# A change to a kernel

A Trainium2 kernel in raw Bass. Each change is traced through the code before it is run; then its result is given, and at the end why.

## The inputs

From the reference program:

~~~python
D_MODEL = 1024
BATCH = 1
SEQ = 512
DEPTH = 1
CHUNK = 64
Q_BLOCK = 128
D_FF = 2816
EPS = 1e-6
GLA_HEADS = 4
GLA_DK = 48
GLA_DV = 96
GLA_RANK = 16
GLA_GATE_NORM = 16.0
DIFF_HEADS = 4
DIFF_DQK = 48
DIFF_DV = 96
CONV_DIM = 256
CONV_WIDTH = 3
NUM_BUCKETS = 32
MAX_DISTANCE = 128
GLA_WIDTH = GLA_HEADS * GLA_DV
DIFF_WIDTH = DIFF_HEADS * DIFF_DV
MIX_WIDTH = GLA_WIDTH + DIFF_WIDTH + CONV_DIM
IN_SPLITS = (GLA_HEADS * GLA_DK, GLA_HEADS * GLA_DK, GLA_WIDTH, GLA_RANK, GLA_WIDTH,
             DIFF_HEADS * 2 * DIFF_DQK, DIFF_HEADS * 2 * DIFF_DQK, DIFF_WIDTH,
             CONV_DIM, CONV_DIM, CONV_DIM)
N_IN = 3088
kernel_name = "hybrid_gla_diffattn_shortconv_macaron"
_drawn_inputs = setup_inputs
def setup_inputs(seed: int = 0) -> dict:
    key = jax.random.key(seed)
    ks = jax.random.split(key, 32)
    f32 = jnp.float32
    def nrm(i, shape, scale):
        return jax.random.normal(ks[i], shape, f32) * scale
    def gain(i, shape):
        return 1.0 + 0.02 * jax.random.normal(ks[i], shape, f32)
    L = DEPTH
    return {
        "x": nrm(0, (BATCH, SEQ, D_MODEL), 1.0),
        "ffn1_norm": gain(1, (L, D_MODEL)),
        "ffn1_gate": nrm(2, (L, D_MODEL, D_FF), D_MODEL ** -0.5),
        "ffn1_up": nrm(3, (L, D_MODEL, D_FF), D_MODEL ** -0.5),
        "ffn1_down": nrm(4, (L, D_FF, D_MODEL), D_FF ** -0.5),
        "mix_norm": gain(5, (L, D_MODEL)),
        "w_in": nrm(6, (L, D_MODEL, N_IN), D_MODEL ** -0.5),
        "gla_gk_up": nrm(7, (L, GLA_RANK, GLA_HEADS * GLA_DK), GLA_RANK ** -0.5),
        "gla_gk_bias": nrm(8, (L, GLA_HEADS * GLA_DK), 0.1),
        "gla_norm": gain(9, (L, GLA_DV)),
        "diff_lambda_q1": nrm(10, (L, DIFF_DQK), 0.1),
        "diff_lambda_k1": nrm(11, (L, DIFF_DQK), 0.1),
        "diff_lambda_q2": nrm(12, (L, DIFF_DQK), 0.1),
        "diff_lambda_k2": nrm(13, (L, DIFF_DQK), 0.1),
        "diff_subln": gain(14, (L, DIFF_DV)),
        "rel_bias": nrm(15, (NUM_BUCKETS, DIFF_HEADS), 0.5),
        "conv_w": nrm(16, (L, CONV_WIDTH, CONV_DIM), CONV_WIDTH ** -0.5),
        "w_out": nrm(17, (L, MIX_WIDTH, D_MODEL), MIX_WIDTH ** -0.5),
        "ffn2_norm": gain(18, (L, D_MODEL)),
        "ffn2_gate": nrm(19, (L, D_MODEL, D_FF), D_MODEL ** -0.5),
        "ffn2_up": nrm(20, (L, D_MODEL, D_FF), D_MODEL ** -0.5),
        "ffn2_down": nrm(21, (L, D_FF, D_MODEL), D_FF ** -0.5),
        "final_norm": gain(22, (D_MODEL,)),
    }
def setup_inputs(seed=0):
    import zlib
    import numpy as np
    out = dict(_drawn_inputs(seed))
    spreads = {}
    factors = {'ffn1_norm': 4.591,
     'gla_gk_bias': 4.232,
     'gla_norm': 8.0,
     'diff_subln': 7.666,
     'ffn2_norm': 8.0,
     'final_norm': 2.822}
    for name, (base, spread) in spreads.items():
        noise = np.random.default_rng([zlib.crc32(name.encode()), seed]).standard_normal(out[name].shape)
        drawn = base * np.exp(spread * noise) if base else spread * noise
        out[name] = __import__('jax').numpy.asarray(drawn.astype(out[name].dtype))
    for name, factor in factors.items():
        out[name] = (out[name] * factor).astype(out[name].dtype)
    return out
~~~

## The kernel

This version passes the check below. Parts that the changes do not touch are left out, as marked.

~~~python
import math
from contextlib import ExitStack
import numpy as np
import concourse.bass as bass
from concourse import mybir
F32 = mybir.dt.float32
F32R = mybir.dt.float32r
U32 = mybir.dt.uint32
ACT = mybir.ActivationFunctionType
ALU = mybir.AluOpType
AX_X = mybir.AxisListType.X
P = 128
D = 1024
S = 512
# ... lines 15 to 27 left out
UPW = KT * P
NATW = 3 * GW
SLOTW = max(UPW, NATW)
WARM_UP = 24
HALF = S // 2
HK = KT // 2
HW = HK * P
PLAIN = 4
FAST = FT - PLAIN
T1, T2, T3, T4, U2 = range(5)
GA, GB, GC = slice(T1, T3), slice(T3, T4), slice(T4, U2 + 1)
# ... lines 39 to 43 left out
PIECEW = UPW // PIECES
# ... lines 45 to 53 left out
DN1 = UP1 + 2 * PLAIN + FAST
# ... lines 55 to 57 left out
DN2 = UP2 + 2 * PLAIN + FAST
# ... lines 59 to 85 left out
def slab_width(s):
    if s < DN1 or WO <= s < DN2:
        return UPW
# ... lines 89 to 91 left out
    return UPW if kind[0] == "T" else kind[3] * GW
# ... lines 93 to 98 left out
def build_layer(nc, xT, up_w, down_w, t_w, nat_w, out_w, gains, gk_up, gk_bias, gla_gain, diff_gain,
                lam_qk, rel_bias, conv_w, onehot, decay_mats, level_masks, ident_c, out):
    tvec = nc.dram_tensor("bias_by_distance", (HEADS * COPIES, 5 * P), F32, kind="Internal")
    with ExitStack() as ctx:
        def sb(name, shape, dt=F32, stack=ctx):
            return stack.enter_context(nc.sbuf_tensor(name, shape, dt))
# ... lines 105 to 110 left out
        with ExitStack() as st:
# ... lines 112 to 115 left out
            raw_u = sb("raw_u", [P, 2, UPW], stack=st)
            t_raw = sb("t_raw", [P, 3, HW], stack=st)
            sb("offset_of_sums", [P, 16], stack=st)
            sum_hi = sb("sum_hi", [P, 5, HW], F32R, stack=st)
            sum_lo = sb("sum_lo", [P, 5, HW], F32R, stack=st)
# ... lines 121 to 128 left out
        with ExitStack() as st:
            sb("below_first", [P, (FT + 2 * KT) * S + 64], stack=st)
            first_raw = sb("first_raw", [P, UPW], stack=st)
            first_hi = sb("first_hi", [P, UPW], F32R, stack=st)
            first_lo = sb("first_lo", [P, UPW], F32R, stack=st)
# ... lines 134 to 159 left out
        raw = sb("raw", [P, 2, SLOTW])
# ... lines 161 to 195 left out
        first_slabs = [(first_raw[:], first_hi[:], first_lo[:]), (raw[:, 1, :], w_hi[:, 1, :], w_lo[:, 1, :])]
# ... lines 197 to 201 left out
        raw_loaded = [sem("raw_loaded0"), sem("raw_loaded1")]
# ... lines 203 to 206 left out
        hi_ready, lo_ready, slab_used = sem("hi_ready"), sem("lo_ready"), sem("slab_used")
# ... lines 208 to 222 left out
        t1_ready, t2_ready, t3_ready, t4_ready = (sem(f"t{i}_ready") for i in (1, 2, 3, 4))
# ... lines 224 to 246 left out
        def slot(s):
            return s % 2
# ... lines 249 to 251 left out
        def _(sp):
            def load(s, src, n=0):
                if not (isinstance(n, int) and s + n < 3):
                    sp.wait_ge(lo_ready, n + (s - 1))
                w = slab_width(s)
                sp.dma_start(raw[:, slot(s), 0:w], src[:, 0:w]).then_inc(raw_loaded[slot(s)], 16)
            def load_unit(f, up0, b, i):
                v = 2 * i + b
                s = up0 + 2 * PLAIN + b
                if isinstance(i, int) and i == 0:
                    load(s, up_w[f, v + PLAIN, 0], 0)
                else:
                    sp.wait_ge(t4_ready, v + (FAST * f - 1))
                    sp.dma_start(raw[:, slot(s), 0:UPW], up_w[f, v + PLAIN, 0]).then_inc(raw_loaded[slot(s)], 16)
                if isinstance(i, int) and i == 0:
                    sp.wait_ge(slab_used, up0 + 2)
                else:
                    sp.wait_ge(gc_lo, v + (FAST * f - 1))
                sp.dma_start(raw_u[:, b, :], up_w[f, v + PLAIN, 1]).then_inc(u_loaded[b], 16)
            def load_ffn(f, up0, dn0):
                for m in range(2 if up0 == 0 else 0, PLAIN):
                    for half in range(2):
                        load(up0 + 2 * m + half, up_w[f, m, half])
                for b in range(2):
                    load_unit(f, up0, b, 0)
                with sp.Fori(1, FAST // 2) as i:
                    for b in range(2):
                        load_unit(f, up0, b, i)
                for d in range(DOWN_SLABS):
                    if d < 2:
                        sp.wait_ge(t4_ready, FAST * (f + 1) - 1 + d)
                    load(dn0 + d, down_w[f, d])
            for k in range(KT):
                sp.dma_start(x[:, k, :], xT[k]).then_inc(x_loaded[k], 16)
            load(2, up_w[0, 1, 0])
            for dst, src in ((ident[:], ident_c), (onehot_s, onehot), (relb[:], rel_bias), (lamin[:], lam_qk),
                             (convw[:], conv_w), (gla_g[:], gla_gain), (diff_g[:], diff_gain)):
                sp.dma_start(dst, src).then_inc(start_loaded, 16)
            load(3, up_w[0, 1, 1])
            load_ffn(0, UP1, DN1)
            for j, kind in enumerate(MIX):
                if kind[0] == "T":
                    load(MX + j, t_w[kind[1]])
                else:
                    load(MX + j, nat_w[kind[1], :, kind[2] * GW:(kind[2] + kind[3]) * GW])
                if j == 1:
                    sp.wait_ge(bias_stored, 16)
            with sp.Fori(0, KT // 2) as i:
                for half in range(2):
                    load(WO + half, out_w[2 * i + half], 2 * i)
            load_ffn(1, UP2, DN2)
            for c in range(2):
                for k in range(0, KT, 2):
                    on_dve, all_dve = sum(FINAL_ON_DVE[:k + 2]), sum(FINAL_ON_DVE)
                    sp.wait_ge(final_ready, c * all_dve + on_dve)
                    sp.wait_ge(pool_final, min(c * (KT - all_dve) + k + 2 - on_dve, 2 * (KT - all_dve)))
                    sp.dma_start(out[k:k + 2, :, half_tokens(c)].rearrange("k p s -> p k s"),
                                 x[:, k:k + 2, half_tokens(c)]).then_inc(out_stored, 16)
            sp.wait_ge(out_stored, 16 * KT)
        @block.gpsimd
        def _(pool):
            def square_tile(phase, k):
                n = KT * phase
                if isinstance(k, int) and k == 0:
                    pool.wait_ge(stat_ready, 2 * phase)
                    pool.tensor_tensor(sq_sum[:], x[:, 0, :], x[:, 0, :], ALU.mult).then_inc(sq_added, 1)
                    return
                pool.wait_ge(sq_added, n + k)
                tile_sq = lz[:, 0, :] if phase == 2 else sq[:]
                pool.tensor_tensor(tile_sq, x[:, k, :], x[:, k, :], ALU.mult).then_inc(squared, 1)
                pool.wait_ge(squared, (n - phase - (KT - 1)) + k)
                pool.tensor_tensor(sq_sum[:], sq_sum[:], tile_sq, ALU.add).then_inc(sq_added, 1)
            def square_phase(phase):
                pool.wait_ge(x_updated, KT * (phase - 1) + 1)
                square_tile(phase, 0)
                with pool.Fori(1, KT) as k:
                    pool.wait_ge(x_updated, k + (KT * (phase - 1) + 1))
                    square_tile(phase, k)
            pool.memset(ones[:], 1.0 / D).then_inc(consts_set, 1)
            pool.memset(eps_t[:], EPS).then_inc(consts_set, 1)
            pool.memset(one_t[:], 1.0).then_inc(consts_set, 1)
            def sums(f, up0, b, i):
                v = 2 * i + b
                s = up0 + 2 * PLAIN + b
                pool.wait_ge(raw_loaded[slot(s)], 16 * i + loads(s))
                pool.wait_ge(u_loaded[b], 16 * i + 16 * (FAST // 2 * f + 1))
                if not (isinstance(i, int) and v + f == 0):
                    pool.wait_ge(ga_lo, v + FAST * f)
                pool.tensor_tensor(t_raw[:, T1, :], raw[:, slot(s), 0:HW], raw_u[:, b, 0:HW], ALU.add)\
                    .then_inc(t1_ready, 1)
                if not (isinstance(i, int) and v + f == 0):
# ... lines 343 to 348 stand in the diff
                s1, s2, s3, s4 = (s_raw[:, :, q, :] for q in (S1, S2, S3, S4))
                pool.wait_ge(xg_ready, KT * (f + 1))
                for n, (out_ap, in0, in1, op) in enumerate((
                        (s1, a22, a21, ALU.subtract), (s3, a11, a21, ALU.subtract), (s2, a11, a22, ALU.add),
                        (s4, a11, a12, ALU.subtract), (s2, a21, s2, ALU.subtract), (s4, s1, s4, ALU.add))):
                    if n >= 4:
                        pool.wait_ge(s_made, 6 * f + n - 1)
                    pool.tensor_tensor(out_ap, in0, in1, op).then_inc(s_made, 1)
            def unit_sums(f, up0):
                activation_sums(f)
                for b in range(2):
                    sums(f, up0, b, 0)
                with pool.Fori(1, FAST // 2) as i:
                    for b in range(2):
                        sums(f, up0, b, i)
            unit_sums(0, UP1)
            pool.wait_ge(start_dve, 2)
            pool.dma_start(tvec.ap(), tv_s).then_inc(bias_stored, 16)
            square_phase(1)
            pool.wait_ge(bias_stored, 16)
            pool.wait_ge(slab_used, MX)
            pool.wait_ge(x_updated, KT)
            for h in range(HEADS):
                for g in range(HEADS):
                    rows = bass.AP(tvec, h * COPIES * 5 * P + P - 1 - g * COPIES, [[5 * P - 1, COPIES], [1, S]])
                    pool.dma_start(dbias[g * COPIES:(g + 1) * COPIES, h, :], rows).then_inc(bias_loaded, 16)
            for dst, src in ((dmat_in, decay_mats), (bias_row, gk_bias), (gkup, gk_up)):
                pool.dma_start(dst, src).then_inc(mix_loaded, 16)
            pool.wait_ge(pv_done, UNITS)
            pool.dma_start(masks[:], level_masks).then_inc(masks_loaded, 16)
            for p in range(2):
                pool.wait_ge(decay_ready, NB * (p + 1))
                pool.wait_ge(tile_copied, T_GK + 2)
                for lv, hs in enumerate(LEVELS):
                    e, g = (a.rearrange("p (n two h) -> p n two h", two=2, h=hs)[:, :, 1, :]
                            for a in (e_dec[:, lv, :], gqk[:, p, :]))
                    pool.tensor_tensor(e, e, g, ALU.mult).then_inc(products_q_ready, 1)
            square_phase(2)
            unit_sums(1, UP2)
            for c in range(2):
                t = half_tokens(c)
                pool.wait_ge(rinv_ready, 4 + c)
                pool.wait_ge(xgain_ready, KT - 1)
                for k in range(KT):
                    if not FINAL_ON_DVE[k]:
                        pool.tensor_tensor(x[:, k, t], x[:, k, t], rinv[:, t], ALU.mult).then_inc(pool_final, 1)
        @block.tensor
        def _(pe):
            def wait_slab(s, n=0):
                pe.wait_ge(lo_ready, n + (s + 1))
            def three(out_ap, a, b, first, last, resumed=False):
                pe.matmul(out_ap, a[0], b[0], start=first, stop=False, skip_group_check=resumed)
                pe.matmul(out_ap, a[0], b[1], start=False, stop=False, skip_group_check=resumed)
                return pe.matmul(out_ap, a[1], b[0], start=False, stop=last, skip_group_check=resumed)
            def part(s, lo, hi):
                return w_hi[:, slot(s), lo:hi], w_lo[:, slot(s), lo:hi]
            def start_lambda():
                pe.wait_ge(rinv_ready, 1)
                pe.wait_ge(start_dve, 1)
                pe.matmul(ps[:, 7, 0:2], ones[0:DK, :], lamprod[:], start=True, stop=True).then_inc(start_mm, 1)
            def start_bias():
                pe.wait_ge(start_loaded, 16 * 7)
                pe.wait_ge(start_act, 1)
                for lo, hi in ((0, S), (S, 5 * P)):
                    last = pe.matmul(ps[:, 6 + lo // S, 0:hi - lo], relb[:], onehot_s[:, lo:hi],
                                     start=True, stop=True)
                last.then_inc(bias_mm, 1)
            def mean_squares(phase):
                pe.wait_ge(sq_added, KT * (phase + 1))
                for b in range(NB):
                    last = pe.matmul(ps[:, STAT, b:b + 1], sq_sum[:, b * P:(b + 1) * P], ones[:, 0:1],
                                     start=True, stop=True)
                last.then_inc(stat_ready, 1)
            def spread_rms(phase):
                pe.wait_ge(diag_ready, phase + 1)
                for b in range(NB):
                    last = pe.matmul(ps[:, STAT, b * P:(b + 1) * P], ones[:], rinv[:, b * P:(b + 1) * P],
                                     start=True, stop=True)
                last.then_inc(stat_ready, 1)
            def first_pair():
# ... lines 429 to 452 left out
            def ffn_up(f, up0):
                phase = 2 * f
                def pair(m):
                    b = m % 2
                    first = m == 0
                    if m + f >= 2:
                        pe.wait_ge(gate_scaled, PLAIN * f + m - 1)
                        pe.wait_ge(h_ready, FT * f + m - 1)
                    g = up0 + 2 * m
# ... lines 462 to 480 left out
                def m1_m2(i, b):
                    v = 2 * i + b
                    s = up0 + 2 * PLAIN + b
                    g_hi, g_lo = w_hi[:, slot(s), :], w_lo[:, slot(s), :]
                    if isinstance(i, int) and i == 0:
                        pe.wait_ge(gate_scaled, PLAIN * f + PLAIN - 1 + b)
# ... lines 487 to 489 left out
                    blocks(A_BANK[b], x_block(0, 0), g_hi[:, 0:HW], g_lo[:, 0:HW], True).then_inc(m1_done, 1)
                    if not (isinstance(i, int) and i == 0):
                        pe.wait_ge(c11_added, v + (FAST * f - 1))
                    blocks(C_BANK[b], x_block(HK, 0), g_hi[:, HW:UPW], g_lo[:, HW:UPW], True)\
# ... lines 494 to 503 left out
                def m6_m5_m7(i, b):
# ... lines 505 to 509 left out
                    blocks(A_BANK[b], s_block(S2), sum_hi[:, T2, :], sum_lo[:, T2, :], False)\
                        .then_inc(m6_done, 1)
                    if isinstance(i, int) and i == 0:
                        pe.wait_ge(h_ready, FT * f + PLAIN - 1 + b)
                    else:
                        pe.wait_ge(c12_done, v + (FAST * f - 1))
                    blocks(B_BANK[b], s_block(S1), sum_hi[:, T1, :], sum_lo[:, T1, :], True)\
# ... lines 517 to 525 left out
                for m in range(1, PLAIN):
# ... lines 527 to 819 left out
        def _(act):
# ... lines 821 to 824 left out
            def split_hi(s, n=0):
# ... lines 826 to 829 left out
                act.wait_ge(raw_loaded[slot(s)], 8 * n + loads(s))
                w = slab_width(s)
                dst = w_hi[:, slot(s), 0:w]
# ... lines 833 to 835 left out
                act.activation(dst, raw[:, slot(s), 0:w], ACT.Copy).then_inc(hi_ready, 1)
# ... lines 837 to 868 left out
            def ffn_up(f, up0):
                gi = 2 * f
                def pair(m):
                    s = up0 + 2 * m
# ... lines 873 to 882 left out
                    act.wait_ge(gate_scaled, PLAIN * f + m + 1)
                    act.activation(gate_s[:, m % 2, :], gate_s[:, m % 2, :], ACT.Silu).then_inc(silu_done, 1)
                    if m and m < PLAIN - 1:
# ... lines 886 to 890 left out
                    if m == PLAIN - 1:
                        ga(0, 0)
                        gb(0, 0)
                def ga(i, b):
                    v = 2 * i + b
                    act.wait_ge(t2_ready, v + (FAST * f + 1))
                    if not (isinstance(i, int) and v + f == 0):
                        act.wait_ge(m5_done, v + FAST * f)
                    act.activation(sum_hi[:, GA, :], t_raw[:, GA, :], ACT.Copy).then_inc(ga_hi, 1)
                def gb(i, b):
                    v = 2 * i + b
                    act.wait_ge(t3_ready, v + (FAST * f + 1))
                    if not (isinstance(i, int) and v + f == 0):
                        act.wait_ge(m7_done, v + FAST * f)
                    act.activation(sum_hi[:, GB, :], t_raw[:, GB, :], ACT.Copy).then_inc(gb_hi, 1)
# ... lines 906 to 916 left out
                def unit(i, b, prev):
                    v = 2 * i + b
                    s = up0 + 2 * PLAIN + b
# ... lines 920 to 930 left out
                    act.wait_ge(t4_ready, v + (FAST * f + 1))
                    act.activation(sum_hi[:, GC, :], raw_u[:, b, :].rearrange("p (a c) -> p a c", a=2), ACT.Copy)\
# ... lines 933 to 936 left out
                for m in range(PLAIN):
# ... lines 938 to 1012 left out
            for k in range(KT):
                if k == KT - 1:
                    act.wait_ge(lo_ready, 1)
# ... lines 1016 to 1108 left out
                if kind[0] == "N" and kind[2] + kind[3] == KT:
                    act.wait_ge(slab_used, MX + j + 1)
                    if kind[1] == NAT_DV:
                        act.wait_ge(diag_ready, 2)
                        act.wait_ge(bias_stored, 16)
                    if kind[1] == NAT_GATE:
                        act.wait_ge(logsig_ready, 1)
                    dst = (dv, gv, ggate)[kind[1]]
                    for b in range(NB):
                        act.activation(dst[:, b, :], ps[:, b, 0:GW], ACT.Silu if kind[1] == NAT_GATE else ACT.Copy,
                                       scale=rnat[:, b:b + 1]).then_inc(nat_copied, 1)
                split_hi(MX + j + 2)
                if j < 2:
                    (root, copy_rms)[j](1)
                side(hook(j, 1))
            def out_tile(i, b):
                m = 2 * i + b
                if isinstance(i, int) and m >= KT - 2:
                    split_hi(WO + m + 2)
                else:
                    split_hi(WO + b + 2, 2 * i)
                act.wait_ge(x_updated, KT + m + 1)
                operand_hi(2, m, 2)
            load_sqrt_table()
            for b in range(2):
                out_tile(0, b)
            with act.Fori(1, KT // 2 - 1) as i:
                for b in range(2):
                    out_tile(i, b)
            for b in range(2):
                out_tile(KT // 2 - 1, b)
            ffn_up(1, UP2)
            ffn_down(1, DN2, None)
        @block.vector
        def _(dve):
            made = [0]
            def result(ins):
                ins.then_inc(dve_result, 1)
                made[0] += 1
                dve.wait_ge(dve_result, made[0])
            def split_lo(s, n=0):
                if isinstance(s, int) and s >= END:
                    return
                dve.wait_ge(hi_ready, n + (s + 1))
                w = slab_width(s)
                lo, hi = w_lo[:, slot(s), 0:w], w_hi[:, slot(s), 0:w]
                if isinstance(s, int) and isinstance(n, int) and s >= END - 3:
                    k = KT * (s - (END - 3))
                    lo, hi = (t[:, k:k + w // P, :].rearrange("p k c -> p (k c)") for t in (last_lo, last_hi))
                dve.tensor_tensor(lo, raw[:, slot(s), 0:w], hi, ALU.subtract).then_inc(lo_ready, 1)
            def operand_lo(phase, k, gi):
                dve.wait_ge(xg_hi_ready, KT * phase + k + 1)
                dve.scalar_tensor_tensor(xg_lo[:, k, :], x[:, k, :], gain[:, gi, bass.ds(k, 1)], xg_hi[:, k, :],
                                         ALU.mult, ALU.subtract).then_inc(xg_lo_ready, 1)
            def final_sum(k):
                dve.wait_ge(final_squared, k + 1)
                if isinstance(k, int) and k == 0:
                    dve.wait_ge(stat_ready, 6)
                    dve.tensor_copy(sq_sum[:], sq[:]).then_inc(sq_added, 1)
                else:
                    dve.wait_ge(sq_added, 3 * KT + k)
                    dve.tensor_tensor(sq_sum[:], sq_sum[:], sq[:], ALU.add).then_inc(sq_added, 1)
            def invert(phase):
                dve.wait_ge(rms_ready, phase + 1)
                result(dve.reciprocal(rnat[:], rnat[:]))
                for b in range(NB):
                    last = dve.tensor_scalar(rinv[:, b * P:(b + 1) * P], ident[:], rnat[:, b:b + 1], float(D),
                                             ALU.mult, ALU.mult)
                last.then_inc(diag_ready, 1)
            def ffn_up(f, up0):
                def pair(m):
                    b = m % 2
                    s = up0 + 2 * m
                    if m == 0:
                        split_lo(s + (2 if f else 3))
                        invert(2 * f)
                        split_lo(s + (3 if f else 4))
                        dve.wait_ge(rinv_ready, 2 * f + 1)
                    dve.wait_ge(slab_used, s + 1)
                    dve.tensor_tensor(gate_s[:, b, :], ps[:, b, :], rinv[:], ALU.mult).then_inc(gate_scaled, 1)
# ... lines 1189 to 1196 stand in the diff
                    dve.wait_ge(silu_done, FT * f + m + 1)
                    dve.tensor_tensor(h[:, m, :], gate_s[:, b, :], ps[:, 2 + b, :], ALU.mult).then_inc(h_ready, 1)
                    if m and m < PLAIN - 1:
                        split_lo(s + 3)
                    if m == 2:
                        for j in range(HK):
# ... lines 1203 to 1219 stand in the diff
                        .then_inc(ga_lo, 1)
                def gb(i, b):
                    dve.wait_ge(gb_hi, 2 * i + b + (FAST * f + 1))
                    dve.tensor_tensor(sum_lo[:, GB, :], t_raw[:, GB, :], sum_hi[:, GB, :], ALU.subtract)\
                        .then_inc(gb_lo, 1)
                def gc(i, b):
                    dve.wait_ge(gc_hi, 2 * i + b + (FAST * f + 1))
                    dve.tensor_tensor(sum_lo[:, GC, :], raw_u[:, b, :].rearrange("p (a c) -> p a c", a=2),
                                      sum_hi[:, GC, :], ALU.subtract).then_inc(gc_lo, 1)
                def c22(i, b):
                    v = 2 * i + b
                    dve.wait_ge(snap_ready[2], v + (FAST * f + 1))
                    dve.scalar_tensor_tensor(h[:, PLAIN + v, HALF:S], ps[:, B_BANK[b], 0:HALF], -1.0, snap[:, 2, :],
                                             ALU.mult, ALU.subtract).then_inc(c22_done, 1)
                def c21(i, b):
                    v = 2 * i + b
                    dve.wait_ge(m4_done, v + (FAST * f + 1))
                    dve.tensor_tensor(gate_s[:, b, HALF:S], ps[:, A_BANK[b], 0:HALF], rinv[:, HALF:S], ALU.mult)\
                        .then_inc(c21_scaled, 1)
                def c12(i, b):
                    v = 2 * i + b
                    dve.wait_ge(m3_done, v + (FAST * f + 1))
                    dve.scalar_tensor_tensor(h[:, PLAIN + v, 0:HALF], ps[:, B_BANK[b], 0:HALF], -1.0, snap[:, 1, :],
                                             ALU.mult, ALU.subtract).then_inc(c12_done, 1)
                def gated(i, b):
                    v = 2 * i + b
                    dve.wait_ge(c12_done, v + (FAST * f + 1))
                    dve.wait_ge(c22_done, v + (FAST * f + 1))
                    dve.wait_ge(silu_done, v + (FT * f + PLAIN + 1))
                    dve.tensor_tensor(h[:, PLAIN + v, :], h[:, PLAIN + v, :], gate_s[:, b, :], ALU.mult)\
                        .then_inc(h_ready, 1)
                def unit(i, b, prev, following):
                    v = 2 * i + b
                    s = up0 + 2 * PLAIN + b
                    if prev:
                        c22(*prev)
                        ga(i, b)
                        gb(i, b)
                    if following:
                        split_lo(s + 1, 2 * i)
                    else:
                        split_lo(s + 2 * i + 1)
                    dve.wait_ge(h_ready, v + (FT * f + PLAIN - 1))
                    dve.wait_ge(snap_ready[0], v + (FAST * f + 1))
                    dve.wait_ge(slab_used, 2 * i + (s + 1))
                    dve.tensor_tensor(gate_s[:, b, 0:HALF], ps[:, C_BANK[b], 0:HALF], snap[:, 0, :], ALU.add)\
                        .then_inc(c11_added, 1)
                    if prev:
                        c21(*prev)
# ... lines 1269 to 1280 stand in the diff
                for m in range(PLAIN):
                    pair(m)
                unit(0, 0, None, (0, 1))
                unit(0, 1, (0, 0), (1, 0))
                if f == 0:
                    start()
                with dve.Fori(1, FAST // 2 - 1) as i:
                    unit(i, 0, (i - 1, 1), (i, 1))
                    unit(i, 1, (i, 0), (i + 1, 0))
                last = FAST // 2 - 1
                unit(last, 0, (last - 1, 1), (last, 1))
                unit(last, 1, (last, 0), None)
                c22(last, 1)
                split_h(f, 0)
                split_h(f, 1)
                c21(last, 1)
                c12(last, 1)
                split_lo(up0 + 2 * PLAIN + FAST + 1)
                gated(last, 1)
            def split_h(f, kk):
                dve.wait_ge(h_hi_ready, FT * f + kk + 1)
                dve.tensor_tensor(h_lo[:, kk, :], h[:, kk, :], h_hi[kk], ALU.subtract).then_inc(h_lo_ready, 1)
            def update(k, bank, scale):
                dve.scalar_tensor_tensor(x[:, k, :], ps[:, bank, :], scale, x[:, k, :], ALU.mult, ALU.add)\
                    .then_inc(x_updated, 1)
            def ffn_down(f, dn0, gi):
                phase = 2 * f + 1
                def tile(m, used):
                    q, b = divmod(m, 2)
                    dve.wait_ge(slab_used, dn0 + used)
                    dve.scalar_tensor_tensor(gate_s[:, b, :], ps[:, DOWN_BANKS[q % 2][b], :], 0.5, rinv[:],
                                             ALU.mult, ALU.mult).then_inc(down_scaled, 1)
                    dve.wait_ge(down_scaled, KT * f + m + 1)
                    dve.tensor_tensor(x[:, m, :], x[:, m, :], gate_s[:, b, :], ALU.add).then_inc(x_updated, 1)
                    if gi is None:
                        final_sum(m)
                    else:
                        operand_lo(phase, m, gi)
                for kk in range(2, 6):
                    split_h(f, kk)
                split_lo(dn0 + 2)
                for kk in range(6, 12):
                    split_h(f, kk)
                split_lo(dn0 + 3)
                for kk in range(12, 17):
                    split_h(f, kk)
                split_lo(dn0 + 4)
                for kk in range(17, FT):
                    split_h(f, kk)
                for d in range(3, DOWN_SLABS):
                    q, i = divmod(d, PAIR_SLABS)
                    if q == KT // 2 - 1 and i == 4:
                        tile(KT - 2, DOWN_SLABS - 3)
                    if dn0 + d + 2 < dn0 + DOWN_SLABS or gi is not None:
                        split_lo(dn0 + d + 2)
                    if q and i in (1, 2):
                        tile(2 * q - 3 + i, PAIR_SLABS * q)
                if gi is None:
                    for c in range(2):
                        last_half(c)
                else:
                    tile(KT - 1, DOWN_SLABS)
            def last_half(c):
                t = half_tokens(c)
                dve.wait_ge(last_done, c + 1)
                dve.scalar_tensor_tensor(gate_s[:, 0, t], ps[:, HALF_BANK[c], 0:HALF], 0.5, rinv[:, t],
                                         ALU.mult, ALU.mult).then_inc(down_scaled, 1)
                dve.wait_ge(down_scaled, 2 * KT + c)
                dve.tensor_tensor(x[:, KT - 1, t], x[:, KT - 1, t], gate_s[:, 0, t], ALU.add).then_inc(x_updated, 1)
                dve.wait_ge(rms_ready, 4 + c)
                b = slice(half_blocks(c)[0], half_blocks(c)[-1] + 1)
                result(dve.reciprocal(rnat[:, b], rnat[:, b]))
                for b in half_blocks(c):
                    last = dve.tensor_scalar(rinv[:, b * P:(b + 1) * P], ident[:], rnat[:, b:b + 1], float(D),
                                             ALU.mult, ALU.mult)
                last.then_inc(diag_ready, 1)
                dve.wait_ge(rinv_ready, 4 + c)
                dve.wait_ge(xgain_ready, KT + c)
                for k in range(KT):
                    if FINAL_ON_DVE[k]:
                        dve.tensor_tensor(x[:, k, t], x[:, k, t], rinv[:, t], ALU.mult).then_inc(final_ready, 1)
            for k in range(KT):
                q, rest = divmod(k, KT // PIECES)
                operand_lo(0, k, 0)
                if rest == 0:
                    for s, (first, hi, lo) in enumerate(first_slabs):
# ... lines 1367 to 1370 left out
                        dve.tensor_tensor(lo[:, piece(q)], first[:, piece(q)], hi[:, piece(q)], ALU.subtract)\
                            .then_inc(piece_lo if q < PIECES - 1 else lo_ready, 1)
            split_lo(2)
            for k in range(1, KT):
                dve.wait_ge(start_squared, k)
                dve.wait_ge(sq_added, k)
                dve.tensor_tensor(sq_sum[:], sq_sum[:], start_sq[k], ALU.add).then_inc(sq_added, 1)
            dve.wait_ge(start_loaded, 16 * 7)
            dve.tensor_tensor(lamprod[:], lamin[:, 0:4:2], lamin[:, 1:4:2], ALU.mult).then_inc(start_dve, 1)
            def start():
# ... lines 1381 to 1389 left out
                result(dve.tensor_scalar(lam[:, 3:4], lam[:, 2:3], LAM_INIT, None, ALU.add))
# ... lines 1391 to 1408 left out
            def attention_max(n):
# ... lines 1410 to 1415 left out
                for mp in range(2):
                    last = dve.tensor_tensor_reduce(
                        out=u[:, n % 3, mp, 0:w], in0=ps[:, 4 + mp, 0:w], in1=dbias[:, h, S - w:S], scale=1.0,
                        scalar=-3e38, op0=ALU.add, op1=ALU.max, accum_out=small[:, col + mp:col + mp + 1])
# ... lines 1420 to 1433 left out
            def gates():
                dve.wait_ge(z_ready, 1)
                dve.tensor_tensor(glog, ps[:, 4:6, :].rearrange("p a (b f) -> p (a b) f", f=2 * P),
                                  bias_row[:, None, :].to_broadcast([P, NB, 2 * P]), ALU.add).then_inc(z_added, 1)
# ... lines 1438 to 1477 left out
            def next_states(chunks):
                for c in chunks:
# ... lines 1480 to 1482 left out
                    for p in range(2):
                        for hd in range(2):
# ... lines 1485 to 1488 left out
                            else:
                                col = 32 + 8 * p + c
                                last = dve.scalar_tensor_tensor(states[r, p, c, v], states[r, p, c - 1, v],
                                                                small[r, col:col + 1], new, ALU.mult, ALU.add)
                    last.then_inc(state_ready, 1)
            def output_norm(which):
                for b in range(NB):
                    dve.wait_ge(o_squared, NB * which + b + 1)
                    dve.tensor_reduce(small[:, 48 + 4 * b:52 + 4 * b],
                                      lz[:, b % 2, 0:GW].rearrange("p (h d) -> p h d", d=DV), AX_X, ALU.add)\
# ... lines 1499 to 1519 left out
            def convolution(c):
# ... lines 1521 to 1526 left out
                for lag, tap in ((1, 1), (2, 0)):
                    result(dve.scalar_tensor_tensor(y[:, lag:S], z[:, 0:S - lag], convw[:, c, tap:tap + 1], y[:, lag:S],
                                                    ALU.mult, ALU.add))
# ... lines 1530 to 1641 left out
def kernel(**inputs):
# ... lines 1643 to 1645 left out
    def up_slabs(gate, up):
        both = np.stack([gate, up]).reshape(2, KT, P, FT, P)
        return both.transpose(3, 0, 2, 1, 4).reshape(FT, 2, P, UPW)
    def down_slabs(w):
        t = w.reshape(FT, P, KT, P)
        out = np.zeros((DOWN_SLABS, P, UPW), w.dtype)
# ... lines 1652 to 1655 left out
    def tile_slabs(w):
        n = w.shape[1] // P
        return w.reshape(KT, P, n, P).transpose(2, 1, 0, 3).reshape(n, P, UPW)
# ... lines 1659 to 1702 left out
~~~

## The check

Each version is built for the chip and then run in the instruction-level simulator with its race detector on. The run must end, and the outputs must be finite and agree with the reference within bounds. A version can fail by a data race, a semaphore race, a deadlock, NaN or inf, wrong values, a read of memory that it has not written, or a refusal by the build. The simulator fills memory that was never written with NaN and refuses most reads of bytes that still belong to an earlier tile. The race detector takes semaphore waits and drains, with what follows from them, as order. Queue order serves between TensorE's matmuls and transposes, except in the row-tile case below; on another engine it does not order a compute instruction's write after an earlier compute instruction's read, whatever the distance. It also counts as data races, when nothing orders them, two engines on one PSUM bank and 32-partition quadrant, reads included; two matmuls from different row tiles of one tiling mode into one bank and quadrant; and two Pool instructions in which different Q7 cores both read or both write the same 16 partitions, the cores being counted from each operand's start partition. A wait on an engine's compute instruction covers its earlier compute instructions. Most reads of SBUF or PSUM bytes last written under another tensor's name are refused, padding included.

## Change 1, to the kernel above

~~~diff
--- before.py
+++ after.py
@@ -343,6 +343,12 @@
                     pool.wait_ge(gb_lo, v + FAST * f)
                 pool.tensor_tensor(t_raw[:, T3, :], raw_u[:, b, 0:HW], raw_u[:, b, HW:UPW], ALU.add)\
                     .then_inc(t3_ready, 1)
+                pool.wait_ge(t1_ready, v + (FAST * f + 1))
+                pool.tensor_tensor(t_raw[:, T2, :], t_raw[:, T1, :], raw_u[:, b, HW:UPW], ALU.add).then_inc(t2_ready, 1)
+                pool.wait_ge(t3_ready, v + (FAST * f + 1))
+                pool.wait_ge(t2_ready, v + (FAST * f + 1))
+                pool.tensor_tensor(raw_u[:, b, 0:HW], t_raw[:, T2, :], raw[:, slot(s), HW:UPW], ALU.add)\
+                    .then_inc(t4_ready, 1)
             def activation_sums(f):
                 a11, a21 = (xg[:, 0:HK, half_tokens(t)] for t in range(2))
                 a12, a22 = (xg[:, HK:KT, half_tokens(t)] for t in range(2))
@@ -1189,8 +1195,6 @@
                     if m > (f == 0):
                         split_lo(s + 2)
                     if m == PLAIN - 1:
-                        t2(0, 0)
-                        t4(0, 0)
                         ga(0, 0)
                         gb(0, 0)
                     dve.wait_ge(slab_used, s + 2)
@@ -1203,17 +1207,6 @@
                             dve.wait_ge(s_hi_ready, HK * f + j + 1)
                             dve.tensor_tensor(s_lo[:, j, :, :], s_raw[:, j, :, :], s_hi[:, j, :, :], ALU.subtract)\
                                 .then_inc(s_lo_ready, 1)
-                def t2(i, b):
-                    v = 2 * i + b
-                    dve.wait_ge(t1_ready, v + (FAST * f + 1))
-                    dve.tensor_tensor(t_raw[:, T2, :], t_raw[:, T1, :], raw_u[:, b, HW:UPW], ALU.add)\
-                        .then_inc(t2_ready, 1)
-                def t4(i, b):
-                    v = 2 * i + b
-                    dve.wait_ge(t3_ready, v + (FAST * f + 1))
-                    dve.wait_ge(t2_ready, v + (FAST * f + 1))
-                    dve.tensor_tensor(raw_u[:, b, 0:HW], t_raw[:, T2, :], raw[:, slot(up0 + 2 * PLAIN + b), HW:UPW],
-                                      ALU.add).then_inc(t4_ready, 1)
                 def ga(i, b):
                     dve.wait_ge(ga_hi, 2 * i + b + (FAST * f + 1))
                     dve.tensor_tensor(sum_lo[:, GA, :], t_raw[:, GA, :], sum_hi[:, GA, :], ALU.subtract)\
@@ -1269,12 +1262,8 @@
                     dve.wait_ge(c11_added, v + (FAST * f + 1))
                     dve.tensor_tensor(gate_s[:, b, 0:HALF], gate_s[:, b, 0:HALF], rinv[:, 0:HALF], ALU.mult)\
                         .then_inc(c11_scaled, 1)
-                    if following:
-                        t2(*following)
                     if prev:
                         c12(*prev)
-                    if following:
-                        t4(*following)
                     gc(i, b)
                     if prev:
                         gated(*prev)
~~~

### Trace

1. Hunks in order.
 - Pool `sums`: gains `T2 = T1 + raw_u[HW:UPW]` (waits `t1_ready`, increments `t2_ready`) and `raw_u[0:HW] = T2 + raw[slot(s), HW:UPW]` (waits `t3_ready` and `t2_ready`, increments `t4_ready`).
 - DVE `pair`, at `m == PLAIN - 1`: loses `t2(0, 0)` and `t4(0, 0)`.
 - DVE: the definitions of `t2` and `t4` go, with their waits on `t1_ready`, `t3_ready` and `t2_ready`.
 - DVE `unit`: loses `t2(*following)` and `t4(*following)`.
 - Shapes, buffers and count formulas are unchanged. No allocation changes.

2. Operand legality. The new Pool instructions are `tensor_tensor` with ALU.add on SBUF tensors, the same form as the T1 and T3 sums. None is in PSUM, which the Trainium skill's PSUM page forbids to GpSimd. Every operand spans partitions 0 to 127, so each Q7 core keeps its own 16 partitions. Legal.

3. Within one Pool unit: are the four sums ordered with each other? T2 reads T1 after `pool.wait_ge(t1_ready, v + (FAST * f + 1))`, the count reached by this unit's T1. The T4 sum overwrites `raw_u[:, b, 0:HW]`, which T1 and T3 read. It waits for `t3_ready` at v + FAST*f + 1, and that covers T3 and everything before it on Pool. It reads T2 after the matching `t2_ready`. All are ordered.

4. Across Pool units: does unit v's T2 write follow unit v-1's read of T2 by the T4 sum? Pool's queue alone does not order a write after a read. For v = 1, f = 0, the T2 write sits behind `t1_ready >= 2`. That is T1 of unit 1, issued after T4 of unit 0, and a wait on an instruction covers its earlier ones. T1's rewrite waits `ga_lo >= 1`, which follows ACT's `ga` and its `t2_ready >= 1`, so the T2 sum's read of T1 is done. ACT's and DVE's reads of the old T2 are behind the same `ga_lo`. T3 is rewritten behind `gb_lo >= 1`. These all close.

5. Consumers. ACT `ga` waits `t2_ready`, now a Pool increment that also covers T1. DVE `ga` waits `ga_hi`, and DVE `gc` waits `gc_hi`, which follows ACT's `t4_ready` wait. `t2_ready` and `t4_ready` each still have one incrementing engine and one increment per unit, so their values stay 1, 2, 3 and so on. No wait of Pool's depends on a later step of its own, and `ga_lo` for unit v-1 needs only `t2_ready` of v-1. No cycle appears among the printed lines.

6. What else did the increments from DVE imply? SP uses `t4_ready` to release a `raw` slot: `sp.wait_ge(t4_ready, v + (FAST * f - 1))`, then the DMA into `raw[:, slot(s), 0:UPW]`. That slot is read by Pool's T1 and T4 sums and also by ACT `split_hi` and DVE `split_lo` for the unit's gate slab: `dve.tensor_tensor(lo, raw[:, slot(s), 0:w], hi, ALU.subtract)`. Before the change, DVE ran `split_lo` of that slab ahead of its `t4`, so `t4_ready` covered the split, and with it ACT's `hi_ready`. Now `t4_ready` comes from Pool, which waits for neither. Is the split covered by another SP wait?

7. Middle trip, v = 4, f = 0. The DMA refills unit 2's slot behind `t4_ready >= 3`. The SP wait just before it, for `raw_u` of v = 3, is `gc_lo >= 2`, so `gc` of unit 1 is done. In DVE `unit` for unit 1, `split_lo(s + 1, 2 * i)` splits unit 2's slab and stands before `gc(i, b)`. The wait on `gc_lo` covers it, so v = 4 is ordered. The same shift holds for later v: `gc(v-3)` follows the split of slab v-2.

8. v = 3: it refills unit 1's slot. The previous SP wait is v = 2's `gc_lo >= 1`, meaning `gc` of unit 0, which follows `split_lo(up0 + 9)`, unit 1's slab. Covered.

9. First trip of the loop, v = 2, f = 0 (i = 1, b = 0). Slot `slot(up0 + 8)` holds unit 0's slab. The SP waits before this DMA, latest first:
 - `t4_ready >= 1`, Pool's T4 of unit 0.
 - In `load_unit` for v = 1: `slab_used >= up0 + 2`, the i == 0 branch, not `gc_lo`.
 - In its `load(up0 + 9)`: `lo_ready >= up0 + 8`, which means slabs up to up0 + 7 are split.
 
 The `gc_lo >= 1` wait of v = 2 stands after its `raw` DMA, so it cannot help.

10. Where is slab up0 + 8 split? In DVE `pair(3)`: s = up0 + 6 and `split_lo(s + 2)` gives up0 + 8, raising `lo_ready` to up0 + 9. SP waits only for up0 + 8, which `pair(2)` reaches with `split_lo(s + 3)` = up0 + 7. So the split of unit 0 lies outside every SP wait.

11. Can Pool's T4 of unit 0 imply it? For v + f == 0 Pool skips `ga_lo` and `gb_lo`. It waits for `raw_loaded`, `u_loaded[0]`, `xg_ready` and `s_made` in `activation_sums`, and its own t-semaphores. `u_loaded[0]` follows `slab_used >= up0 + 2`. None follows from the split of up0 + 8 by ACT or DVE. So SP may start the DMA of unit 2's gate slab over `raw` while ACT and DVE still have to read unit 0's there. Nothing orders DVE's read with that write.

12. f = 1, v = 2. The SP waits have the same form, `t4_ready >= FAST + 1` and `lo_ready >= up0 + 8`. Pool's unit 0 waits `ga_lo >= FAST`, which is the previous FFN's last unit. The same gap recurs.

13. Down slabs: `load(dn0 + d, ...)` keeps its own `lo_ready` wait beside `t4_ready`, which covers the last units' splits.

14. Forecast. The arithmetic and the Pool ordering hold. The moved increment, however, no longer carries DVE's `split_lo` of unit 0's slab, and the v = 2 refill of `raw` in `load_unit` has no substitute. The race detector should report that DMA write against the read of `raw` by `split_lo` (or `split_hi`). Corrupted values could follow but come later, so a data race is met first.

Verdict before the run: it fails with a data race (chance of passing: 5 in 100).

### Result

The version failed with a data race.

~~~text
RaceCondition: Single-core race (core 0)
WRITE(raw) without proper synchronization with prior op READ(raw) which is Activation instruction #59, but this WRITE is only synchronized with Activation instructions through #53. The current op is SDMA packets on HWDGE queue of SP (qSPDynamicHW) engines 0,1,2,3,4,5,6,7,8,9,10,11,12,13,14,15 (#25 on engine 0).
Prior Instruction I-4817 : ACT Activation wait:S[raw_loaded0]>=64 out=[dt.float32r@w_hi_set:[[2304, 128], [1, 1024]]] in=[dt.float32@raw_set:[[2304, 128], [1, 1024]], 0, 1, 0] func=ActivationFunctionType.Copy  update:S[hi_ready]++1
Current Instruction I-102 :  SP DMACopy out=[dt.float32@raw_set:[[2304, 128], [1, 1024]], R64[SP_bcreg0_lo:SP_bcreg0_hi]] in=[dt.float32@up_w_set:R[SP_tmp_100][[1024, 128], [1, 1024]], R64[SP_bcreg0_lo:SP_bcreg0_hi]] queue=qSPDynamicHW mode=Copy oob_is_err=True cce_op=AluOpType.bypass single_packet=False ant_dge_precooked=True  update:S[raw_loaded0]+=16
~~~

## Trying a fix

Steps 9 to 11 found this fault. The write is the v = 2 `raw` DMA of `load_unit`; ACT #59, which waits for `raw_loaded0` >= 64, is `split_hi` of slab 8, that is `up0 + 8`. Step 12 names its repeat at f = 1. The refill needs `lo_ready` through slab v - 2; `lo_ready` follows `hi_ready`.

~~~diff
--- before.py
+++ after.py
@@ -263,4 +263,5 @@
                 else:
                     sp.wait_ge(t4_ready, v + (FAST * f - 1))
+                    sp.wait_ge(lo_ready, 2 * i + (s - 1))
                     sp.dma_start(raw[:, slot(s), 0:UPW], up_w[f, v + PLAIN, 0]).then_inc(raw_loaded[slot(s)], 16)
                 if isinstance(i, int) and i == 0:
~~~

At v = 2 the added count is `up0 + 9`, reached by the split of slab `up0 + 8`; each later v raises it by one, in both FFNs. `t4_ready` still covers Pool's reads. No deadlock is expected: DVE's former `t4` stood after the same split, so SP already depended on it. The remaining risk is a second hazard of the moved sums in left-out lines, such as those that reuse the memory of `t_raw` and `raw_u`. Chance of passing: 89 in 100.

The patched version passed the check.

The run confirms that the added wait removes the reported race and brings no deadlock or second failure in the check; the patched version was not run on a chip. The patch cures the fault and keeps the sums on Pool. From v = 3 on, SP's earlier `gc_lo` wait already covers the split, so the new wait orders nothing more there. SP's refill again depends on DVE's split, an independence given up.

## Why change 1 failed

The deciding rule is that only semaphore waits and drains, with what follows from them, order the refill after the read; by the code and the message, nothing of the kind did here. In the earlier kernel DVE's `t4(0, 0)` came after `split_lo(s + 2)` in `pair(3)`, so its increment carried both engines' reads to SP.

A chip could be harmed: the Trainium skill's architecture page calls unsynchronised concurrent access to one memory a real hazard. Whether timing exposes it there is not run.

The trace in hindsight. Steps 9 to 11 decided it and hold.

Step 5 is false where it says "`ga_lo` for unit v-1 needs only `t2_ready` of v-1": ACT's `ga` also waits `m5_done` after the first unit, and DVE's `ga` waits `ga_hi` and stands behind earlier DVE work such as the previous unit's `gc`, whose `gc_hi` depends on `t4_ready`. The patched version keeps all these waits and ran to its end, so no deadlock arises from them.

Step 14 left open which split is named: the message names ACT's. Step 12's recurrence at f = 1 was not reached in the failing version; the patch's wait covers it too, since `s` follows `up0`.

To carry over. When an instruction that increments a semaphore moves to another engine, list the earlier reads and writes that the semaphore covered, on the old engine and on the engines that it had waited for, and check every wait on that semaphore for what it no longer orders, especially at first trips where other waits are skipped.
